# A change to a kernel

A Trainium2 kernel in raw Bass. Each change is traced through the code before it is run; then its result is given, and at the end why.

## The inputs

From the reference program:

~~~python
D_MODEL = 1024
BATCH = 1
SEQ = 128
DEPTH = 1
DEC_BATCH = 1
DEC_SEQ = 512
PAST_LEN = 128
GRID_W = 64
GLA_HEADS = 4
GLA_DK = D_MODEL // 16
GLA_DV = D_MODEL // 8
GLA_WIDTH = GLA_HEADS * GLA_DV
GATE_RANK = 16
GATE_NORM = 16.0
CHUNK = 64
POOL_WINDOWS = (2, 4, 8, 16)
POOL_GROUPS = 4
POOL_WIDTH = D_MODEL // 2
POOL_GC = POOL_WIDTH // POOL_GROUPS
MIX_WIDTH = GLA_WIDTH + POOL_WIDTH
N_EXPERTS = 16
CAPACITY_FACTOR = 2
D_FF_EXPERT = ((8 * D_MODEL // 3 + 127) // 128) * 128
SPLITS = (GLA_HEADS * GLA_DK, GLA_HEADS * GLA_DK, GLA_WIDTH, GLA_WIDTH, GATE_RANK, GATE_RANK, POOL_WIDTH)
IN_COLS = sum(SPLITS)
EPS = 1e-6
kernel_name = "hybrid_gla_pool_ecmoe_diffusion_step"
_drawn_inputs = setup_inputs
def setup_inputs(seed: int = 0) -> dict:
    key = jax.random.key(seed)
    ks = jax.random.split(key, 24)
    f32 = jnp.float32
    D = D_MODEL
    nrm = lambda k, shape, s: jax.random.normal(k, shape, f32) * s
    st_shape = (DEC_BATCH, DEPTH, GLA_HEADS, GLA_DK, GLA_DV)
    return {
        "x_prompt": nrm(ks[0], (BATCH, SEQ, D), 1.0),
        "x_sample": nrm(ks[1], (DEC_BATCH, DEC_SEQ, D), 1.0),
        "state_gla_fwd": nrm(ks[2], st_shape, 1.0),
        "state_gla_bwd": nrm(ks[3], st_shape, 1.0),
        "c": nrm(ks[4], (DEC_BATCH, D), 1.0),
        "c_ctx": nrm(ks[5], (D,), 1.0),
        "norm_mix_g": 1.0 + nrm(ks[6], (DEPTH, D), 0.02),
        "w_ada": nrm(ks[7], (DEPTH, D, 6 * D), 0.5 * D ** -0.5),
        "b_ada": nrm(ks[8], (DEPTH, 6 * D), 0.02),
        "w_in": nrm(ks[9], (DEPTH, D, IN_COLS), D ** -0.5),
        "w_a_up_f": nrm(ks[10], (DEPTH, GATE_RANK, GLA_HEADS * GLA_DK), GATE_RANK ** -0.5),
        "b_a_f": nrm(ks[11], (DEPTH, GLA_HEADS * GLA_DK), 0.1),
        "w_a_up_b": nrm(ks[12], (DEPTH, GATE_RANK, GLA_HEADS * GLA_DK), GATE_RANK ** -0.5),
        "b_a_b": nrm(ks[13], (DEPTH, GLA_HEADS * GLA_DK), 0.1),
        "gla_norm_g": 1.0 + nrm(ks[14], (DEPTH, GLA_DV), 0.02),
        "w_pool": nrm(ks[15], (DEPTH, POOL_GROUPS, POOL_GC, POOL_GC), POOL_GC ** -0.5),
        "pool_scale": 1.0 + nrm(ks[16], (DEPTH, POOL_WIDTH), 0.1),
        "w_out": nrm(ks[17], (DEPTH, MIX_WIDTH, D), MIX_WIDTH ** -0.5),
        "norm_ffn_g": 1.0 + nrm(ks[18], (DEPTH, D), 0.02),
        "w_router": nrm(ks[19], (DEPTH, D, N_EXPERTS), D ** -0.5),
        "w_e_gate": nrm(ks[20], (DEPTH, N_EXPERTS, D, D_FF_EXPERT), D ** -0.5),
        "w_e_up": nrm(ks[21], (DEPTH, N_EXPERTS, D, D_FF_EXPERT), D ** -0.5),
        "w_e_down": nrm(ks[22], (DEPTH, N_EXPERTS, D_FF_EXPERT, D), D_FF_EXPERT ** -0.5),
        "final_norm_g": 1.0 + nrm(ks[23], (D,), 0.02),
    }
def setup_inputs(seed=0):
    import zlib
    import numpy as np
    out = dict(_drawn_inputs(seed))
    spreads = {}
    factors = {'state_gla_fwd': 8.0,
     'state_gla_bwd': 8.0,
     'gla_norm_g': 8.0,
     'norm_ffn_g': 8.0,
     'final_norm_g': 2.905}
    for name, (base, spread) in spreads.items():
        noise = np.random.default_rng([zlib.crc32(name.encode()), seed]).standard_normal(out[name].shape)
        drawn = base * np.exp(spread * noise) if base else spread * noise
        out[name] = __import__('jax').numpy.asarray(drawn.astype(out[name].dtype))
    for name, factor in factors.items():
        out[name] = (out[name] * factor).astype(out[name].dtype)
    return out
~~~

## The kernel

This version passes the check below. Parts that the changes do not touch are left out, as marked.

~~~python
from contextlib import ExitStack
import concourse.bass as bass
from concourse import mybir
F32 = mybir.dt.float32
F32R = mybir.dt.float32r
U32 = mybir.dt.uint32
ALU = mybir.AluOpType
ACT = mybir.ActivationFunctionType
AX_X = mybir.AxisListType.X
P = 128
D = 1024
KD = D // P
L_LAT, L_CTX = 512, 128
T_LAT = L_LAT // P
TILES = T_LAT + 1
NTOK = L_LAT + L_CTX
LAT, CTX = 0, 1
HEADS, DK, DV, CHUNK = 4, 64, 128, 64
# ... lines 19 to 22 left out
EXPERTS = 16
# ... lines 24 to 27 left out
UNIT = 2048
RAW_SLOTS = 11
# ... lines 30 to 41 left out
PRE = [("ada", b, kh) for b in ADA_ORDER[2:] for kh in range(2)]
# ... lines 43 to 58 left out
W0_SLOT = 2
# ... lines 60 to 77 left out
def pre_split(n):
    if n < ADA0:
        return (split_count(n) - 1) % SPLIT
    return n - WOUT0
# ... lines 82 to 88 stand in the diff
def expert_units():
    order = [(kind, 0, q) for kind in ("gate", "up") for q in range(CH)]
    return order + [("down", ph, q) for ph in range(PHASES) for q in range(4)]
BODY = expert_units()
# ... lines 93 to 97 left out
GATE_BANKS, UP_BANKS, DOWN_BANKS = (0, 3, 1, 2, 4, 5), (6, 7, 0, 3, 1, 2), (4, 5)
# ... lines 99 to 102 left out
def build(nc, x_prompt, x_sample, state_fwd, state_bwd, c, c_ctx, norm_mix_g, w_ada, b_ada, w_in,
          w_a_up_f, b_a_f, w_a_up_b, b_a_b, gla_norm_g, w_pool, pool_scale, w_out, norm_ffn_g,
          w_router, w_e_gate, w_e_up, w_e_down, final_norm_g, consts, pos, y_prompt, y_sample,
          out_fwd, out_bwd):
    ctx = ExitStack()
    with ctx:
        base = (nc.sbuf_base + 63) // 64 * 64
        KB = 1024
        RAW = base
        HT = RAW + PRE_RING * UNIT * 4
        ST = HT + 40 * KB
        SPL = RAW + RAW_SLOTS * UNIT * 4
        DR = SPL + 2 * SPLIT * UNIT * 4
# ... lines 116 to 120 left out
        raw = at("raw", [P, RAW_SLOTS, UNIT], F32, RAW)
        ring = at("ring", [P, RING, EXP_UNIT], F32, RAW)
        w_hi = at("w_hi", [P, SPLIT, UNIT], F32R, SPL)
        w_lo = at("w_lo", [P, SPLIT, UNIT], F32R, SPL + SPLIT * UNIT * 4)
# ... lines 125 to 146 left out
        rstd = keep("rstd", [P, 20])
# ... lines 148 to 165 left out
        S = at("S", [P, 24, HP, DV], F32, ST)
        x2 = at("x2", [P, TILES, D], F32, ST)
        xn = at("xn", [P, TILES, D], F32, DR)
        ada_f = [at(f"ada_f{q}", [P, UNIT], F32, SPL + (q % 2 * SPLIT + q // 2) * UNIT * 4) for q in range(4)]
        ada_l = [at(f"ada_l{q}", [P, UNIT], F32, SPL + q * UNIT * 4) for q in range(2 * SPLIT)]
# ... lines 171 to 173 left out
        w0_hi = at("w0_hi", [P, UNIT], F32R, DR)
        w0_lo = at("w0_lo", [P, UNIT], F32R, DR + 8 * KB)
# ... lines 176 to 225 left out
        acc_sb = at("acc_sb", [P, TILES, D], F32, RAW)
        fin_g = at("fin_g", [P, D], F32, RAW + 20 * KB)
        fjunk = at("fjunk", [P, D], F32, RAW + 2 * EXP_UNIT * 4)
        ident = const[:, K_ID:K_ID + P]
# ... lines 230 to 233 left out
        psum = ctx.enter_context(nc.psum_tensor("bank", [P, 8, 512], F32))
        bank = [psum[:, n, :] for n in range(8)]
        def last_bank(t):
            b = (0, 2, 6, 4, 0)[t]
            return psum[:, b:b + 2, :].rearrange("p b n -> p (b n)")
# ... lines 239 to 242 left out
        def pre_place(n):
            slot = pre_slot(n)
            return ada_l[SPLIT_SLOTS.index(slot)] if slot in SPLIT_SLOTS else raw[:, slot, :]
# ... lines 246 to 264 left out
        def sem(name):
            return ctx.enter_context(nc.semaphore(name))
        vec_in, id_in, const_in, pos_in, w0_in = map(sem, ("vec_in", "id_in", "const_in", "pos_in", "w0_in"))
        pos_set, pos_ps, x_row, ada_used, scaled, w0_h, w0_l = map(sem, ("pos_set", "pos_ps", "x_row", "ada_used", "scaled", "w0_h", "w0_l"))
        tile_in = [sem(f"tile_in{t}") for t in range(TILES)]
        small_in, up_in, state_in, xs_out, x_back, fin_in = map(sem, ("small_in", "up_in", "state_in", "xs_out", "x_back", "fin_in"))
        raw_full = [sem(f"raw_full{n}") for n in range(RING)]
        ring_full = raw_full
        xg_in = [sem(f"xg_in{t}") for t in range(ROW_TILES)]
        acc_out, xn2_out, scattered, out_done, mod_in, q_set = map(sem, (
            "acc_out", "xn2_out", "scattered", "out_done", "mod_in", "q_set"))
        hi_done, lo_done, unit_used = map(sem, ("hi_done", "lo_done", "unit_used"))
        act_step, dve_step, pool_step = map(sem, ("act_step", "dve_step", "pool_step"))
        cleared, pool_turn = sem("cleared"), sem("pool_turn")
        vecT_ps, vecT_sb, cond_set, parts_set = map(sem, ("vecT_ps", "vecT_sb", "cond_set", "parts_set"))
        x_pos, x_sq, x_rt, x_norm = map(sem, ("x_pos", "x_sq", "x_rt", "x_norm"))
        xT_act, xT_dve = map(sem, ("xT_act", "xT_dve"))
        mod_row, mod_ps, mod_done, gate_ps, gate_out, gate_in, gatef_sb = map(sem, ("mod_row", "mod_ps", "mod_done", "gate_ps", "gate_out", "gate_in", "gatef_sb"))
        xT_ps, hl_done, hc_done, h_hi, h_lo = map(sem, ("xT_ps", "hl_done", "hc_done", "h_hi", "h_lo"))
        wza_h, wza_l, za_ps, za_sb = map(sem, ("wza_h", "wza_l", "za_ps", "za_sb"))
        la_ps, la_abs, la_exp, la_min, la_ln, la_done = map(sem, ("la_ps", "la_abs", "la_exp", "la_min", "la_ln", "la_done"))
        win_ps, evac_act, evac_dve = map(sem, ("win_ps", "evac_act", "evac_dve"))
        g_s1, g_exp, g_kst, g_attn, g_kstT, g_mask, g_kcopy, g_kv, g_kvs = map(sem, (
            "g_s1", "g_exp", "g_kst", "g_attn", "g_kstT", "g_mask", "g_kcopy", "g_kv", "g_kvs"))
        scan_done, o_ps, o_sq, o_rt, o_n = map(sem, ("scan_done", "o_ps", "o_sq", "o_rt", "o_n"))
        p_ps, p_sb, m_ps, m_hi, m_lo = map(sem, ("p_ps", "p_sb", "m_ps", "m_hi", "m_lo"))
        wo_ps, wo_ev, x2_sq, x2_rt, x2_n = map(sem, ("wo_ps", "wo_ev", "x2_sq", "x2_rt", "x2_n"))
        xt_ps, xt_act, xt_dve, lg_ps, wrt_set, brow_ps, brow_set = map(sem, (
            "xt_ps", "xt_act", "xt_dve", "lg_ps", "wrt_set", "brow_ps", "brow_set"))
        r_sub, r_exp, r_pr, r_prT = map(sem, ("r_sub", "r_exp", "r_pr", "r_prT"))
        ada_in = [sem(f"ada_in{q}") for q in range(4)]
        gate_bias, x2_rc = map(sem, ("gate_bias", "x2_rc"))
        primed = sem("primed")
        topk, idx_ps, idx_sb = map(sem, ("topk", "idx_ps", "idx_sb"))
        xe_t, xe_m, xe_done = map(sem, ("xe_t", "xe_m", "xe_done"))
        silu_done, hid_done, hT_done, y_done, gate_set = map(sem, ("silu_done", "hid_done", "hT_done", "y_done", "gate_set"))
        y_free = sem("y_free")
# ... lines 302 to 307 stand in the diff
            kind, b, kh = PRE[n]
            if kind == "ada":
                w, c0 = w_ada[0], b * 512
            elif kind == "win":
# ... lines 312 to 315 left out
        def expert_source(e, first, kind, ph, q):
            rows_ = slice(parts_in(kind, q)[0], parts_in(kind, q)[-1] + 1)
# ... lines 318 to 321 left out
        def ring_unit(j):
            kind, _, q = BODY[j]
# ... lines 324 to 338 left out
        def _(sp):
            def load(dst, src, done):
                sp.dma_start(dst, src).then_inc(done, 16)
            for row, v, n in ((V_C, c[0], KD), (V_CCTX, c_ctx, KD), (V_BADA, b_ada[0], 48), (V_GMIX, norm_mix_g[0], KD)):
                load(vecs[row:row + n, :], v.rearrange("(k p) -> k p", p=P), vec_in)
            for q in range(4):
                b, kh = ADA_ORDER[q // 2], q % 2
                load(ada_f[q].rearrange("p (k n) -> p k n", k=4), rows(w_ada[0, kh * 512:(kh + 1) * 512, b * 512:(b + 1) * 512]), ada_in[q])
            load(raw[:, W0_SLOT, :].rearrange("p (k n) -> p k n", k=4), rows(w_in[0, 0:512, WIN_BLOCKS[0]:WIN_BLOCKS[0] + 512]), w0_in)
            for n in LOADS:
                if n == NPRE - 1:
                    sp.wait_ge(g_s1, TILES)
                    for h in range(2):
                        sp.dma_start(gfab[64 * h:64 * h + 64, :], b_ada[0:1, 5 * D + 512 * h:5 * D + 512 * h + 512].broadcast_to([64, 512])).then_inc(gate_bias, 16)
                    for q in range(4):
                        sp.dma_start(gfc[32 * q:32 * q + 32, :], b_ada[0:1, 5 * D + 256 * q:5 * D + 256 * q + 256].broadcast_to([32, 256])).then_inc(gate_bias, 16)
                if n >= FRONT:
                    last = [q for q in range(n) if pre_slot(q) == pre_slot(n)]
                    if last and PRE[last[-1]][0] == "ada":
                        _, b, kh = PRE[last[-1]]
                        sp.wait_ge(ada_used, ada_count(b, kh))
                    elif last:
                        sp.wait_ge(lo_done, split_count(last[-1]))
# ... lines 362 to 368 stand in the diff
                    load(wza[:, :, :], rows(w_in[0, :, 1536:1568]), small_in)
                    load(wpool[:, :, :], w_pool[0].rearrange("g c d -> c g d"), small_in)
                    load(wrt[:, :, :], rows(w_router[0]), small_in)
                    load(const[:, P:K_COLS], consts[:, P:K_COLS], const_in)
            def expert_load(j, e, first):
                load(ring_unit(j), expert_source(e, first, *BODY[j]), ring_full[EXP_SLOTS[j % RING]])
            def fill(n):
                if n < 2:
                    sp.wait_ge(lo_done, split_count(max(pre_last(n), pre_last(n + 1))))
                elif n == 2:
                    sp.wait_ge(unit_used, NSPLIT)
                elif n == 8:
                    sp.wait_ge(x2_n, TILES)
                    sp.wait_ge(acc_out, 16 * (TILES + 1))
                elif n == 10:
                    sp.wait_ge(xn2_out, 16 * T_LAT)
                    sp.wait_ge(xn2_ctx, 16)
                    sp.wait_ge(xt_ps, 2 * TILES)
                    sp.wait_ge(lg_ps, TILES)
            for j in range(EXP_UNITS):
                if j < RING:
                    fill(j)
                else:
                    sp.wait_ge(unit_used, unit(j - RING, 0) + 1)
                expert_load(j, 0, 0)
            with sp.Fori(0, EXPERTS - 1) as i:
                for j in range(EXP_UNITS):
                    sp.wait_ge(unit_used, unit(j - RING + EXP_UNITS, i) + 1)
                    expert_load(j, i, 1)
            sp.wait_ge(unit_used, unit(RING + 1, EXPERTS - 1) + 1)
            sp.wait_ge(scattered, 32 * (EXPERTS - 1))
# ... lines 400 to 410 stand in the diff
            def step(ins):
                n[0] += 1
                ins.then_inc(pool_step, 1)
                pool.wait_ge(pool_step, n[0])
# ... lines 415 to 421 left out
            step(nc.gpsimd.memset(wup[:, :], 0.0))
# ... lines 423 to 462 left out
            for t in range(TILES):
                tok = slice(t * P, (t + 1) * P)
# ... lines 465 to 484 left out
            step(nc.gpsimd.tensor_copy(idx_f[:, :], idxS[:, 2 * EXPERTS - 2:2 * EXPERTS]))
            for h in range(2):
                step(nc.gpsimd.memset(iota[64 * h:64 * h + 64, 0, 0:1], float(h)))
            for q in range(4):
                step(nc.gpsimd.memset(iota[32 * q:32 * q + 32, 1, 0:1], float(q)))
            w = 1
            while w < P:
                for a in range(2):
                    step(nc.gpsimd.tensor_scalar(iota[:, a, w:2 * w], iota[:, a, 0:w], float(2 * w * (a + 1)), None, ALU.add))
# ... lines 494 to 498 left out
            def rows_of(i):
# ... lines 500 to 509 left out
                pool.wait_ge(y_done, 2 * i + 4)
# ... lines 511 to 515 left out
                        in_=y[:, :], in_offset=None,
                        compute_op=ALU.add).then_inc(scattered, 16)
                pool.wait_ge(scattered, 32 * i + 32)
                pool.sem_inc(y_free, 1)
            pool.wait_ge(acc_out, 16 * (TILES + 1))
# ... lines 521 to 526 stand in the diff
            def tokens(t):
                rows_ = slice(t * P, (t + 1) * P)
                act.dma_start(x_all[:, t, :], x_sample[0, rows_, :] if t < T_LAT else x_prompt[0]).then_inc(tile_in[t], 16)
            def step(ins):
                n[0] += 1
                ins.then_inc(act_step, 1)
                act.wait_ge(act_step, n[0])
            def high(u):
# ... lines 535 to 542 left out
                nc.scalar.copy(hi, raw[:, pre_slot(u), :]).then_inc(hi_done, 1)
# ... lines 544 to 552 left out
            nc.scalar.copy(vecT[:, :], bank[7][:, 0:V_ROWS]).then_inc(vecT_sb, 1)
# ... lines 554 to 556 left out
            step(nc.scalar.activation(rstd[:, TILES:TILES + 1], eps[:, :], ACT.Sqrt))
            def square(t):
# ... lines 559 to 561 left out
                nc.scalar.activation(rstd[:, t:t + 1], ss[:, t:t + 1], ACT.Sqrt, bias=eps[:, :], scale=1.0 / D).then_inc(x_rt, 1)
            def turned(t):
                act.wait_ge(xT_ps, 2 * t + 1)
                nc.scalar.copy(hT[:, 0:4, t * P:(t + 1) * P], bank[2 * (t % 2)][:, :].rearrange("p (k n) -> p k n", k=4)).then_inc(xT_act, 1)
            def mod_rows(b):
                q = place_of(b)
                act.wait_ge(ada_used, ada_count(b, 1))
                if q >= 2:
                    act.wait_ge(mod_ps, q - 1)
                nc.scalar.copy(modrow[:, q % 2, :], ada_bank(b)[:, :]).then_inc(mod_row, 1)
            def high_row(k):
                act.wait_ge(hl_done, k + 1)
                act.wait_ge(hc_done, k + 1)
                nc.scalar.copy(hT_part(0, k), hT[:, k, :]).then_inc(h_hi, 1)
            square(0)
            square(1)
            square(2)
            turned(0)
# ... lines 580 to 594 stand in the diff
            mod_rows(1)
            high(WIN0 + 1)
            mod_rows(3)
            for k in range(4, KD):
                high_row(k)
# ... lines 600 to 632 left out
            for t in range(TILES):
# ... lines 634 to 638 left out
                nc.scalar.copy(kst[t % 2][:, :, :], bank[6][:, :].rearrange("p (c t) -> p c t", c=4)).then_inc(g_kcopy, 1)
                mod_rows(ADA_FIRST + t)
# ... lines 641 to 643 left out
                for ch in range(2):
                    act.wait_ge(g_kv, 2 * t + ch + 1)
                    kv = bank[7 - ch][:, :].rearrange("p (a h v) -> p a h v", a=2, h=HP)
                    for direction in range(2):
                        slot = state_slot(t, ch, direction, False)
                        nc.scalar.copy(S[:, slot], kv[:, direction]).then_inc(g_kvs, 1)
                if t == TILES - 1:
                    mod_rows(9)
                    high(WOUT0)
            for t in range(TILES):
                act.wait_ge(p_ps, t + 1)
                nc.scalar.copy(pT[:, :, t * P:(t + 1) * P], bank[5 + t % 2][:, :].rearrange("p (g t) -> p g t", g=4)).then_inc(p_sb, 1)
            def mix_high(blocks, ctx_bank, done, unit_between=None):
# ... lines 657 to 663 left out
                for m, _ in blocks:
                    h = m % HEADS
                    nc.scalar.activation(mix[:, T_LAT, 0, mix_at(m), :], bank[ctx_bank][:, h * P:(h + 1) * P], ACT.Copy, scale=mix_scale(m)).then_inc(m_hi, 1)
            def o_squares(tiles):
# ... lines 668 to 673 left out
                cols = slice(tiles[0] * HEADS, tiles[-1] * HEADS + HEADS)
                nc.scalar.activation(rstd[:, cols], ss[:, cols], ACT.Sqrt, bias=eps[:, :], scale=1.0 / DV).then_inc(o_rt, 1)
            mix_high(POOL_MIX, POOL_CTX, 0)
            act.wait_ge(mod_ps, ADA_BLOCKS - 1)
            nc.scalar.copy(mrows[:, :], bank[6][0:48, 0:P]).then_inc(mod_row, 1)
# ... lines 679 to 686 left out
            def square_row(t):
# ... lines 688 to 690 left out
                nc.scalar.activation(rstd[:, t:t + 1], ss[:, t:t + 1], ACT.Sqrt, bias=eps[:, :], scale=1.0 / D).then_inc(x2_rt, 1)
            def turned_row(t, q):
# ... lines 693 to 695 left out
                nc.scalar.copy(xT[:, 4 * q:4 * q + 4, :], bank[4 + q][:, :].rearrange("p (k n) -> p k n", k=4)).then_inc(xt_act, 1)
# ... lines 697 to 707 left out
            nc.scalar.activation(rstd[:, TILES:TILES + 1], eps[:, :], ACT.Sqrt).then_inc(primed, 1)
            square_row(T_LAT)
            act.wait_ge(x2_rc, 1)
            nc.scalar.activation(xn2[:, T_LAT, :], x2[:, T_LAT, :], ACT.Copy, scale=rstd[:, T_LAT:TILES]).then_inc(x2_n, 1)
# ... lines 712 to 724 left out
            nc.scalar.activation(rstd[:, TILES:TILES + 1], eps[:, :], ACT.Sqrt).then_inc(f_sq, 1)
            act.wait_ge(f_sq, 1)
            for t in range(TILES):
                if t < ADDED:
                    act.wait_ge(f_add, t + 1)
                else:
                    act.wait_ge(own_ps, 2 * t + (2 if t < T_LAT else 4))
                nc.scalar.activation(fjunk[:, :], acc_sb[:, t, :] if t < ADDED else last_bank(t), ACT.Square,
                                     accum_out=ss[:, t:t + 1]).then_inc(f_sq, 1)
                act.wait_ge(f_sq, t + 2)
                nc.scalar.activation(rstd[:, t:t + 1], ss[:, t:t + 1], ACT.Sqrt, bias=eps[:, :], scale=1.0 / D).then_inc(f_rt, 1)
        @block.vector
        def _(dve):
            n = [0]
            def step(ins):
                n[0] += 1
                ins.then_inc(dve_step, 1)
                dve.wait_ge(dve_step, n[0])
# ... lines 743 to 747 left out
            def low(u):
                dve.wait_ge(hi_done, split_count(u))
                hi, lo = (w_hi[:, pre_split(u), :], w_lo[:, pre_split(u), :]) if pre_split(u) < SPLIT else (w_hix[:, :], w_lox[:, :])
                nc.vector.tensor_tensor(lo, raw[:, pre_slot(u), :], hi, ALU.subtract).then_inc(lo_done, 1)
# ... lines 752 to 757 left out
            def norm(t):
                dve.wait_ge(x_rt, t + 1)
                step(nc.vector.reciprocal(rstd[:, t:t + 1], rstd[:, t:t + 1]))
                nc.vector.tensor_scalar(xn[:, t, :], x_all[:, t, :], rstd[:, t:t + 1], None, ALU.mult).then_inc(x_norm, 1)
            def turned(t):
                dve.wait_ge(xT_ps, 2 * t + 2)
                nc.vector.tensor_copy(hT[:, 4:8, t * P:(t + 1) * P], bank[2 * (t % 2) + 1][:, :].rearrange("p (k n) -> p k n", k=4)).then_inc(xT_dve, 1)
            def mod_columns(b):
# ... lines 766 to 771 left out
                step(nc.vector.reduce_sum(modP[:, :, 0:2], q, AX_X))
                nc.vector.tensor_tensor(modT[:, 4 * b:4 * b + 4, :], modP[:, :, 0:2], bias, ALU.add).then_inc(mod_done, 1)
            dve.wait_ge(id_in, 16)
            nc.vector.tensor_copy(pos_sel[:, :, :], ident[0:8, 0:8].unsqueeze(2).broadcast_to([8, 8, GRID_W])).then_inc(pos_set, 1)
            nc.vector.reduce_sum(parts_of[:, :], ident.rearrange("p (j r) -> p r j", j=4)[:, 0:2, :], AX_X).then_inc(parts_set, 1)
            def scale_rows(half):
                ks = slice(4 * half, 4 * half + 4)
                dve.wait_ge(mod_done, 2 * half + 2)
                gm = vecT[:, V_GMIX + 4 * half:V_GMIX + 4 * half + 4].unsqueeze(2).broadcast_to([P, 4, 2])
                nc.vector.scalar_tensor_tensor(out=scaleA[:, ks, :], in0=modT[:, 8 + 4 * half:12 + 4 * half, :], scalar=1.0, in1=gm, op0=ALU.add, op1=ALU.mult).then_inc(
                    scaled if half == 0 else mod_done, 1)
                if half == 0:
# ... lines 784 to 786 left out
            def modulated(k):
                for s, lo, hi, done in ((LAT, 0, L_LAT, hl_done), (CTX, L_LAT, NTOK, hc_done)):
                    nc.vector.tensor_scalar(hT[:, k, lo:hi], hT[:, k, lo:hi], scaleA[:, k, s:s + 1],
                                            modT[:, k, s:s + 1], ALU.mult, ALU.add).then_inc(done, 1)
            def low_row(k):
                dve.wait_ge(h_hi, k + 1)
                nc.vector.tensor_tensor(hT_part(1, k), hT[:, k, :], hT_part(0, k), ALU.subtract).then_inc(h_lo, 1)
# ... lines 794 to 798 left out
            place(3)
            norm(2)
            turned(0)
            norm(3)
# ... lines 803 to 814 stand in the diff
            modulated(0)
            modulated(1)
            low_row(0)
# ... lines 818 to 823 stand in the diff
            nc.vector.tensor_tensor(wza_both[:, :, 2 * RANK:4 * RANK], wza[:, :, :], wza_hi[:, :, 0:2 * RANK], ALU.subtract).then_inc(wza_l, 1)
            mod_columns(1)
            low(WIN0 + 1)
            mod_columns(3)
# ... lines 828 to 837 left out
            for b in range(4):
# ... lines 839 to 851 left out
                if b == 1:
                    for t in range(TILES):
                        dve.wait_ge(la_ln, t + 1)
                        dve.wait_ge(la_min, t + 1)
                        nc.vector.tensor_tensor(la[:, t, :], la[:, t, :], lt[:, t, :], ALU.subtract).then_inc(la_done, 1)
                if b < 2:
                    low(WIN0 + 2 * b + 4)
            def gla_decays(t):
# ... lines 860 to 869 left out
                for a in range(2):
                    end = ebs[:, a].rearrange("p h (c t) -> p h c t", c=2)[:, :, :, CHUNK - 1 if a == 0 else 0]
                    part(nc.vector.tensor_copy(dec[:, t, a], end))
                    part(nc.vector.scalar_tensor_tensor(out=qds[:, a], in0=qk[:, 0], scalar=DK ** -0.5, in1=ebs[:, a], op0=ALU.mult, op1=ALU.mult))
                    part(nc.vector.tensor_tensor(kis[:, a], qk[:, 1], ens[:, a], ALU.mult))
                fence()
                for a in range(2):
                    ins = nc.vector.tensor_tensor(kss[:, a].rearrange("p h (c t) -> p (h c) t", c=2),
                                                  kis[:, a].rearrange("p h (c t) -> p (h c) t", c=2),
                                                  dec[:, t, a].rearrange("p h c -> p (h c)").unsqueeze(2).broadcast_to([P, 4, CHUNK]), ALU.mult)
# ... lines 880 to 883 left out
            def scores(t):
# ... lines 885 to 887 left out
                for par in range(2):
                    part(nc.vector.tensor_tensor(scratch[par], bank[4 + par][:, :].rearrange("p (a h t) -> p a h t", a=2, h=HP), masks, ALU.mult))
                fence()
                for par in range(2):
                    ins = nc.vector.tensor_tensor(attn[:, t].rearrange("p (h q) t -> p h q t", q=2)[:, :, par], scratch[par][:, 0], scratch[par][:, 1], ALU.add)
# ... lines 893 to 898 left out
            def scan(t, ch, direction, signal=None):
                a, b = state_slot(t, ch, direction, True), state_slot(t, ch, direction, False)
                for hp in range(HP):
                    ins = nc.vector.scalar_tensor_tensor(out=S[:, b, hp, :], in0=S[:, a, hp, :], scalar=dec[:, t, direction, hp, ch:ch + 1],
                                                         in1=S[:, b, hp, :], op0=ALU.mult, op1=ALU.add)
# ... lines 904 to 927 left out
            nc.vector.scalar_tensor_tensor(out=scaleF[:, :, :], in0=modT[:, 32:40, :], scalar=1.0, in1=gf, op0=ALU.add, op1=ALU.mult).then_inc(mod_done, 1)
# ... lines 929 to 941 left out
            def mix_low(blocks, ctx_bank, done, unit_between=None):
                for q, (m, b) in enumerate(blocks):
                    dve.wait_ge(m_hi, done + q + 1)
                    nc.vector.scalar_tensor_tensor(out=mix[:, 0:T_LAT, 1, mix_at(m), :], in0=bank[b][:, :].rearrange("p (t n) -> p t n", t=T_LAT),
                                                   scalar=mix_scale(m), in1=mix[:, 0:T_LAT, 0, mix_at(m), :], op0=ALU.mult, op1=ALU.subtract).then_inc(m_lo, 1)
# ... lines 947 to 949 left out
                for m, _ in blocks:
                    h = m % HEADS
                    nc.vector.scalar_tensor_tensor(out=mix[:, T_LAT, 1, mix_at(m), :], in0=bank[ctx_bank][:, h * P:(h + 1) * P],
                                                   scalar=mix_scale(m), in1=mix[:, T_LAT, 0, mix_at(m), :], op0=ALU.mult, op1=ALU.subtract).then_inc(m_lo, 1)
            def o_norm(tiles, pair):
                dve.wait_ge(o_rt, pair + 1)
                cols = slice(tiles[0] * HEADS, tiles[-1] * HEADS + HEADS)
                step(nc.vector.reciprocal(rstd[:, cols], rstd[:, cols]))
                for t in tiles:
# ... lines 959 to 962 left out
                    nc.vector.tensor_tensor(on[:, t], on[:, t], proj[:, t, 3, :].rearrange("p (h v) -> p h v", h=HEADS), ALU.mult).then_inc(o_n, 1)
# ... lines 964 to 971 left out
            for st in (LAT, CTX):
                nc.vector.tensor_tensor(wrtS[:, st], wrt[:, :, :], scaleF[:, :, st].unsqueeze(2).broadcast_to([P, KD, EXPERTS]), ALU.mult).then_inc(wrt_set, 1)
# ... lines 974 to 977 left out
            def residual(t, half):
                cols = slice(half * 512, half * 512 + 512)
                if t < T_LAT:
                    dve.wait_ge(wo_ps, 2 * t + half + 1)
                else:
                    dve.wait_ge(unit_used, split_count(WOUT0 + 2 * half + 1))
                step(nc.vector.tensor_tensor(wtmp[:, :], bank[2 * (t % 2) + half][:, :], gate_a[:, CTX if t == T_LAT else LAT, cols], ALU.mult))
                nc.vector.tensor_tensor(x2[:, t, cols], x2[:, t, cols], wtmp[:, :], ALU.add).then_inc(wo_ev, 1)
                dve.wait_ge(wo_ev, 2 * t + half + 1)
            def norm2(t):
                dve.wait_ge(x2_rt, t + 1)
                step(nc.vector.reciprocal(rstd[:, t:t + 1], rstd[:, t:t + 1]))
                nc.vector.tensor_scalar(xn2[:, t, :], x2[:, t, :], rstd[:, t:t + 1], None, ALU.mult).then_inc(x2_n, 1)
# ... lines 991 to 995 left out
            def less_max(t):
# ... lines 997 to 999 left out
                nc.vector.tensor_scalar(pr[:, t, :], lg, prm[:, t:t + 1], None, ALU.subtract).then_inc(r_sub, 1)
            def share(t):
                dve.wait_ge(r_exp, t + 1)
                step(nc.vector.reciprocal(prs[:, t:t + 1], prs[:, t:t + 1]))
                nc.vector.tensor_scalar(pr[:, t, :], pr[:, t, :], prs[:, t:t + 1], None, ALU.mult).then_inc(r_pr, 1)
# ... lines 1005 to 1035 left out
            def rows_tile(i, t):
# ... lines 1037 to 1040 left out
                nc.vector.tensor_tensor(xe[:, t], xe[:, t], mtab[:, 2 + st, :].unsqueeze(2).broadcast_to([P, CH, TOK]), ALU.mult).then_inc(xe_m, 1)
# ... lines 1042 to 1053 left out
            for r in range(CAP_LAT // 8):
# ... lines 1055 to 1057 left out
                if r == 2:
                    dve.wait_ge(x2_rt, TILES)
                    nc.vector.reciprocal(rstd[:, T_LAT:TILES], rstd[:, T_LAT:TILES]).then_inc(x2_rc, 1)
# ... lines 1061 to 1075 left out
            step(nc.vector.tensor_copy(gif[:, CAP_LAT:SLOTS], gi[:, CAP_LAT:SLOTS]))
            step(nc.vector.tensor_scalar(gif[:, CAP_LAT:SLOTS], gif[:, CAP_LAT:SLOTS], float(L_LAT), None, ALU.add))
# ... lines 1078 to 1092 left out
            def activated(k, i):
# ... lines 1094 to 1098 left out
                nc.vector.tensor_tensor(sg[:, k, :], sg[:, k, :], bank[UP_BANKS[k]][:, 0:GCOLS], ALU.mult).then_inc(hid_done, 1)
# ... lines 1100 to 1103 left out
            def weigh(i, last):
# ... lines 1105 to 1107 left out
                nc.vector.scalar_tensor_tensor(out=yab[:, :], in0=bank[DOWN_BANKS[0]][:, :], scalar=gate_cur[:, 0:1], in1=gfab[:, :], op0=ALU.mult, op1=ALU.mult).then_inc(y_done, 1)
                nc.vector.scalar_tensor_tensor(out=yc[:, :], in0=bank[DOWN_BANKS[1]][:, 0:256], scalar=gate_cur[:, 1:2], in1=gfc[:, :], op0=ALU.mult, op1=ALU.mult).then_inc(y_done, 1)
                if not last:
                    dve.wait_ge(y_done, 2 * i + 4)
# ... lines 1112 to 1130 left out
            dve.sem_inc(y_done, 2)
# ... lines 1132 to 1134 left out
            def gathered(t):
                dve.wait_ge(tile_in[t], 32)
                dve.wait_ge(own_ps, 2 * t + 2)
                nc.vector.tensor_tensor(acc_sb[:, t, :], acc_sb[:, t, :], last_bank(t), ALU.add).then_inc(f_add, 1)
            def final(t):
                dve.wait_ge(f_rt, t + 1)
# ... lines 1141 to 1152 stand in the diff
            def product(out, xh, xl, wh, wl, first, last):
                nc.tensor.matmul(out, xh, wh, start=first, stop=False)
                nc.tensor.matmul(out, xh, wl, start=False, stop=False)
                return nc.tensor.matmul(out, xl, wh, start=False, stop=last)
# ... lines 1157 to 1166 left out
            nc.tensor.transpose(bank[7][:, 0:V_ROWS], vecs[:, :], ident[0:V_ROWS, 0:V_ROWS]).then_inc(vecT_ps, 1)
# ... lines 1168 to 1193 left out
            def ada_turn(b):
                p = place_of(b)
                pe.wait_ge(mod_row, p + 1)
                if 1 <= p < ADA_FIRST:
                    pe.wait_ge(mod_done, p)
                for j in range(4):
                    last = nc.tensor.transpose(turn_bank(b)[:, j * P:(j + 1) * P], modrow[:, p % 2, j * P:(j + 1) * P], ident)
                last.then_inc(mod_ps, 1)
            def turn_tile(t):
                pe.wait_ge(x_norm, t + 1)
                if t == 1:
                    pe.wait_ge(x_row, T_LAT)
                for q in range(2):
                    if t >= 2:
                        pe.wait_ge(xT_act if q == 0 else xT_dve, t - 1)
# ... lines 1209 to 1214 stand in the diff
            ada(0, 0)
            ada(0, 1)
            turn_tile(0)
            ada(2, 0)
            turn_tile(1)
            pe.wait_ge(vecT_sb, 1)
# ... lines 1221 to 1229 stand in the diff
                    pe.wait_ge(wza_l, 1)
                    pe.wait_ge(mod_row, ADA_FIRST)
                for cols, out in ((slice(0, L_LAT), bank[5][0:SLOTS, :]), (slice(L_LAT, NTOK), bank[6][0:SLOTS, 0:P])):
                    nc.tensor.matmul(out, wza_both[:, kk, :], hT_part(0, kk)[:, cols], start=kk == 0, stop=False)
                    last = nc.tensor.matmul(out, wza_hi[:, kk, :], hT_part(1, kk)[:, cols], start=False, stop=kk == KD - 1)
# ... lines 1235 to 1244 left out
            def first_block(kk, wh, wl):
                pe.wait_ge(h_hi, kk + 1)
                pe.wait_ge(h_lo, kk + 1)
                for t in range(TILES):
                    tok = slice(t * P, (t + 1) * P)
# ... lines 1250 to 1252 left out
            w0 = [w[:, :].rearrange("p (k n) -> p k n", k=4) for w in (w0_hi, w0_lo)]
            pe.wait_ge(w0_h, 1)
            pe.wait_ge(w0_l, 1)
            first_block(0, *w0)
            first_block(1, *w0)
            ada(1, 0)
# ... lines 1259 to 1264 stand in the diff
            ada_turn(3)
            for kk in range(4):
                decay_rows(kk)
            split_ready(WIN0 + 1)
# ... lines 1269 to 1271 left out
            def gla_1(t):
# ... lines 1273 to 1280 left out
                for cq in range(4):
                    nc.tensor.transpose(bank[2][:, cq * P:(cq + 1) * P], proj[:, t, 0, cq * P:(cq + 1) * P], ident)
# ... lines 1283 to 1285 left out
            for b in range(1, 4):
                for kh in range(2):
# ... lines 1288 to 1290 left out
                    for t in range(TILES):
                        tok = slice(t * P, (t + 1) * P)
# ... lines 1293 to 1308 left out
            def gla_2(t):
# ... lines 1310 to 1313 left out
                for a in range(2):
                    for h in range(HEADS):
                        hp, r = h // 2, slice(h % 2 * DK, h % 2 * DK + DK)
# ... lines 1317 to 1321 left out
                for cc in range(4):
                    last = nc.tensor.transpose(bank[6][:, cc * P:(cc + 1) * P], kstT[s][:, cc, :], ident)
                last.then_inc(g_kstT, 1)
            def gla_3(t):
                s = t % 2
                pe.wait_ge(g_kcopy, t + 1)
                for q in range(4):
                    for ch in range(2):
                        rows_ = slice(ch * CHUNK, (ch + 1) * CHUNK)
# ... lines 1331 to 1358 left out
            ada_turn(9)
# ... lines 1360 to 1363 left out
            for m, _ in POOL_MIX:
# ... lines 1365 to 1368 left out
            nc.tensor.transpose(bank[6][0:48, 0:P], modT[:, 16:40, :].rearrange("p k s -> p (k s)"), ident).then_inc(mod_ps, 1)
            def o_rows(t):
                for hp in range(HP):
# ... lines 1372 to 1374 left out
                    for a in range(2):
                        for ch in range(2):
                            tok = slice(ch * CHUNK, (ch + 1) * CHUNK)
                            for par in range(2):
                                r = slice(par * DK, par * DK + DK)
# ... lines 1380 to 1393 left out
            def mixed(t, half, kh, ks):
                u = WOUT0 + 2 * half + kh
                if t == 0:
                    split_ready(u)
                turned_over = t == 0 and half == 0
                start = kh == int(turned_over)
                if t >= 2 and start and ks[0] == 0:
                    pe.wait_ge(wo_ev, 2 * (t - 2) + half + 1)
                wh, wl = parts(u, 4)
                for k in ks:
                    kk = 4 * kh + k
                    last = product(bank[2 * (t % 2) + half][:, :], mix[:, t, 0, mix_at(kk), :], mix[:, t, 1, mix_at(kk), :], wh[:, k, :], wl[:, k, :],
# ... lines 1406 to 1411 left out
            def turn_row(t):
                pe.wait_ge(x2_n, t + 1)
                for q in range(2):
# ... lines 1415 to 1419 left out
                    for k in range(4):
                        last = nc.tensor.transpose(bank[4 + q][:, k * P:(k + 1) * P], xn2[:, t, (4 * q + k) * P:(4 * q + k + 1) * P], ident)
                    last.then_inc(xt_ps, 1)
            def logits(t):
# ... lines 1424 to 1429 left out
                    pe.wait_ge(xt_dve, t + 1)
                else:
                    pe.wait_ge(xt_act, t + 2)
                out = bank[7][:, t * EXPERTS:(t + 1) * EXPERTS]
# ... lines 1434 to 1442 stand in the diff
                last = nc.tensor.matmul(bank[6][0:2, 0:EXPERTS], modT[:, 24 + k, :], wrt[:, k, :], start=k == 0, stop=k == KD - 1)
            last.then_inc(brow_ps, 1)
            pe.wait_ge(o_n, 2)
            pe.wait_ge(m_hi, 2 * HEADS)
            mixed(0, 0, 1, every)
            pe.wait_ge(o_n, T_LAT)
            for m, b in HEAD_MIX:
                if b == 7:
                    pe.wait_ge(o_n, TILES)
                for t in range(T_LAT):
                    last = nc.tensor.transpose(bank[b][:, t * P:(t + 1) * P], on[:, t, m, :], ident)
                last.then_inc(m_ps, 1)
            for m, _ in HEAD_MIX:
                last = nc.tensor.transpose(bank[HEAD_CTX][:, m * P:(m + 1) * P], on[:, T_LAT, m, :], ident)
# ... lines 1457 to 1481 left out
            for t in range(T_LAT):
                last = nc.tensor.transpose(bank[6][0:EXPERTS, t * P:(t + 1) * P], pr[:, t, :], ident)
# ... lines 1484 to 1486 left out
            def turn_table(out, table):
                return nc.tensor.transpose(out, table, ident[0:EXPERTS, 0:EXPERTS])
# ... lines 1489 to 1491 left out
            def turn_probs():
                pe.wait_ge(r_pr, TILES)
                nc.tensor.transpose(bank[7][0:EXPERTS, P:2 * P], pr[:, T_LAT, :], ident).then_inc(r_prT, 1)
            def turn_results():
# ... lines 1496 to 1502 left out
                for h in range(2):
                    last = nc.tensor.matmul(bank[6][64 * h:64 * h + 64, :], parts_of[:, LAT:LAT + 1].broadcast_to([P, 64]), modrow[:, h, :], start=True, stop=True)
                last.then_inc(gate_ps, 1)
                for q in range(4):
# ... lines 1507 to 1517 stand in the diff
            def into(j, k):
                kind, _, c = BODY[j]
                ph, t = HALVES[k]
                b = GATE_BANKS[k] if kind == "gate" else UP_BANKS[k]
# ... lines 1522 to 1525 left out
            def down(j, i):
                kind, ph, q = BODY[j]
                w = ring_unit(j)
                for n, c in enumerate(parts_in(kind, q)):
                    first, stop = ph == 0 and c == 0, ph == PHASES - 1 and c == DC - 1
                    for h in range(2):
                        for t in range(2):
                            r = 64 * h + 32 * t
                            nc.tensor.matmul(bank[DOWN_BANKS[0]][r:r + 32, :], hidT[:, ph, t, c, :], w[:, n, 512 * h:512 * h + 512], start=first, stop=stop)
                    for g in range(4):
                        last = nc.tensor.matmul(bank[DOWN_BANKS[1]][32 * g:32 * g + 32, 0:256], hidT[:, ph, 2, c, :], w[:, n, 256 * g:256 * g + 256], start=first, stop=stop)
                last.then_inc(unit_used, 1)
            def gate_free(k, i):
                if i == 0:
                    return
                if GATE_BANKS[k] in DOWN_BANKS:
                    pe.wait_ge(y_done, 2 * i + 1 + DOWN_BANKS.index(GATE_BANKS[k]))
                else:
                    pe.wait_ge(hid_done, 6 * (i - 1) + UP_BANKS.index(GATE_BANKS[k]) + 1)
            def up_free(k, i):
                if UP_BANKS[k] in GATE_BANKS:
                    pe.wait_ge(silu_done, 6 * i + GATE_BANKS.index(UP_BANKS[k]) + 1)
                elif i == 0:
                    pe.wait_ge(y_done, 2)
                else:
# ... lines 1551 to 1559 stand in the diff
                            if t == 0:
                                if j == 2:
                                    turn_rows(2, 4)
                                if j == 5:
# ... lines 1564 to 1599 left out
                for j in range(2 * CH, EXP_UNITS):
                    _, ph, q = BODY[j]
                    if q == 0:
                        pe.wait_ge(hT_done, 6 * i + 3 * ph + 9)
                    if j == 2 * CH:
                        pe.wait_ge(silu_done, 6 * i + 6)
                        pe.wait_ge(y_done, 2 * i + 2)
# ... lines 1607 to 1610 left out
            def last_rows(t):
# ... lines 1612 to 1614 left out
                if t == TILES - 1:
                    pe.wait_ge(f_add, 1)
                if t >= ADDED:
                    pe.wait_ge(tile_in[t], 32)
                    if b in DOWN_BANKS:
# ... lines 1620 to 1626 stand in the diff
                        nc.tensor.matmul(bank[b + half], own[r, t, :], yab[r, :], start=t < ADDED, stop=True).then_inc(own_ps, 1)
                        continue
                    for q in (half, half + 2):
                        last = nc.tensor.matmul(bank[b + q // 2][:, q % 2 * 256:q % 2 * 256 + 256], own[32 * q:32 * q + 32, t, :], yc[32 * q:32 * q + 32, :], start=False, stop=half == 1)
                        last.then_inc(own_ps, 1)
                    pe.wait_ge(own_ps, 2 * t + 2 * half + 2)
# ... lines 1633 to 1676 left out
~~~

## The check

Each version is built for the chip and then run in the instruction-level simulator with its race detector on. The run must end, and the outputs must be finite and agree with the reference within bounds. A version can fail by a data race, a semaphore race, a deadlock, NaN or inf, wrong values, a read of memory that it has not written, or a refusal by the build. The simulator fills memory that was never written with NaN and refuses most reads of bytes that still belong to an earlier tile.

## Change 1, to the kernel above

~~~diff
--- before.py
+++ after.py
@@ -82,7 +82,7 @@
 def slot_user(n):
     users = [q for q in range(n) if PRE[q][0] != "ada" and pre_split(q) == pre_split(n)]
     return users[-1] if users else None
-ADDED = 2
+ADDED = 4
 EXP_SLOTS = (0, 1, 8, 9, 10, 11, 4, 7, 5, 6, 2, 3)
 V_C, V_CCTX, V_BADA, V_GMIX, V_GFFN, V_GGLA, V_PSC, V_ROWS = 0, 8, 16, 64, 72, 80, 81, 85
 K_ID, K_TRIF, K_TRIB, K_POOL, K_COLS = 0, 128, 256, 384, 384 + 8 * 128
@@ -302,6 +302,7 @@
         xn2_ctx = sem("xn2_ctx")
         gate_half, up_half = map(sem, ("gate_half", "up_half"))
         f_sq, f_rt, f_done, f_add, own_ps, own_set = map(sem, ("f_sq", "f_rt", "f_done", "f_add", "own_ps", "own_set"))
+        f_rc, f_pool = map(sem, ("f_rc", "f_pool"))
         def rows(ap):
             return ap.rearrange("(k p) n -> p k n", p=P)
         def pre_source(n):
@@ -362,7 +363,7 @@
                     elif pre_slot(n) in SPLIT_SLOTS:
                         sp.wait_ge(unit_used, split_count(split_user(pre_slot(n))))
                     else:
-                        sp.wait_ge(w0_l, 1)
+                        sp.wait_ge(w0_l, 2)
                 load(pre_place(n).rearrange("p (k n) -> p k n", k=4), pre_source(n),
                      raw_full[pre_slot(n)])
                 if n == FRONT - 1:
@@ -400,11 +401,17 @@
             for t in range(TILES):
                 load(acc_sb[:, t, :], acc_dram[t * P:(t + 1) * P, :], tile_in[t])
             sp.dma_start(fin_g[:, :], final_norm_g.unsqueeze(0).broadcast_to([P, D])).then_inc(fin_in, 16)
-            for t in range(TILES):
-                sp.wait_ge(f_done, t + 1)
-                dst = y_sample[0, t * P:(t + 1) * P, :] if t < T_LAT else y_prompt[0]
-                load(dst, acc_sb[:, t, :], out_done)
-            sp.wait_ge(out_done, 16 * TILES)
+            for t in (1, 2, 0, 3):
+                if t == 0:
+                    sp.wait_ge(f_pool, 1)
+                else:
+                    sp.wait_ge(f_done, t)
+                load(y_sample[0, t * P:(t + 1) * P, :], acc_sb[:, t, :], out_done)
+            for half in range(2):
+                cols = slice(half * 512, half * 512 + 512)
+                sp.wait_ge(f_done, T_LAT + half)
+                load(y_prompt[0][:, cols], acc_sb[:, T_LAT, cols], out_done)
+            sp.wait_ge(out_done, 16 * (TILES + 1))
         @block.gpsimd
         def _(pool):
             n = [0]
@@ -521,6 +528,12 @@
             pool.sem_inc(y_free, 1)
             with pool.Fori(0, EXPERTS - 1) as i:
                 rows_of(i)
+            pool.wait_ge(fin_in, 16)
+            pool.wait_ge(f_add, 1)
+            pool.wait_ge(f_rc, 1)
+            n[0] += 2 * (EXPERTS - 1)
+            step(nc.gpsimd.tensor_scalar(acc_sb[:, 0, :], acc_sb[:, 0, :], rstd[:, 0:1], None, ALU.mult))
+            nc.gpsimd.tensor_tensor(acc_sb[:, 0, :], acc_sb[:, 0, :], fin_g[:, :], ALU.mult).then_inc(f_pool, 1)
         @block.scalar
         def _(act):
             n = [0]
@@ -580,15 +593,21 @@
             square(3)
             turned(1)
             mod_rows(0)
+            def first_high(half):
+                cols = slice(half * (UNIT // 2), (half + 1) * (UNIT // 2))
+                nc.scalar.copy(w0_hi[:, cols], raw[:, W0_SLOT, cols]).then_inc(w0_h, 1)
             square(4)
+            mod_rows(2)
             turned(2)
             act.wait_ge(w0_in, 16)
-            nc.scalar.copy(w0_hi[:, :], raw[:, W0_SLOT, :]).then_inc(w0_h, 1)
-            mod_rows(2)
+            first_high(0)
             turned(3)
             turned(4)
-            for k in range(4):
-                high_row(k)
+            high_row(0)
+            high_row(1)
+            first_high(1)
+            high_row(2)
+            high_row(3)
             act.wait_ge(small_in, 48)
             nc.scalar.copy(wza_hi[:, :, 0:2 * RANK], wza[:, :, :]).then_inc(wza_h, 1)
             nc.scalar.copy(wza_both[:, :, 0:2 * RANK], wza[:, :, :]).then_inc(wza_h, 1)
@@ -803,12 +822,15 @@
             turned(1)
             mod_columns(0)
             norm(4)
+            def first_low(half):
+                cols = slice(half * (UNIT // 2), (half + 1) * (UNIT // 2))
+                dve.wait_ge(w0_h, half + 1)
+                nc.vector.tensor_tensor(w0_lo[:, cols], raw[:, W0_SLOT, cols], w0_hi[:, cols], ALU.subtract).then_inc(w0_l, 1)
             turned(2)
-            turned(3)
-            dve.wait_ge(w0_h, 1)
-            nc.vector.tensor_tensor(w0_lo[:, :], raw[:, W0_SLOT, :], w0_hi[:, :], ALU.subtract).then_inc(w0_l, 1)
             mod_columns(2)
             scale_rows(0)
+            first_low(0)
+            turned(3)
             turned(4)
             dve.wait_ge(xT_act, TILES)
             dve.wait_ge(xT_dve, TILES)
@@ -818,6 +840,7 @@
             modulated(2)
             low_row(1)
             modulated(3)
+            first_low(1)
             low_row(2)
             low_row(3)
             dve.wait_ge(wza_h, 2)
@@ -1141,12 +1164,19 @@
                 step(nc.vector.reciprocal(rstd[:, t:t + 1], rstd[:, t:t + 1]))
                 if t < ADDED:
                     dve.wait_ge(f_add, t + 1)
-                nc.vector.scalar_tensor_tensor(out=acc_sb[:, t, :], in0=acc_sb[:, t, :] if t < ADDED else last_bank(t), scalar=rstd[:, t:t + 1],
-                                               in1=fin_g[:, :], op0=ALU.mult, op1=ALU.mult).then_inc(f_done, 1)
+                    nc.vector.scalar_tensor_tensor(out=acc_sb[:, t, :], in0=acc_sb[:, t, :], scalar=rstd[:, t:t + 1], in1=fin_g[:, :],
+                                                   op0=ALU.mult, op1=ALU.mult).then_inc(f_done, 1)
+                    return
+                for half in range(2):
+                    cols = slice(half * 512, half * 512 + 512)
+                    nc.vector.scalar_tensor_tensor(out=acc_sb[:, t, cols], in0=last_bank(t)[:, cols], scalar=rstd[:, t:t + 1], in1=fin_g[:, cols],
+                                                   op0=ALU.mult, op1=ALU.mult).then_inc(f_done, 1)
             dve.wait_ge(fin_in, 16)
             for t in range(ADDED):
                 gathered(t)
-            for t in range(TILES):
+            dve.wait_ge(f_rt, 1)
+            nc.vector.reciprocal(rstd[:, 0:1], rstd[:, 0:1]).then_inc(f_rc, 1)
+            for t in range(1, TILES):
                 final(t)
         @block.tensor
         def _(pe):
@@ -1209,6 +1239,10 @@
                     for k in range(4):
                         last = nc.tensor.transpose(bank[2 * (t % 2) + q][:, k * P:(k + 1) * P], xn[:, t, (4 * q + k) * P:(4 * q + k + 1) * P], ident)
                     last.then_inc(xT_ps, 1)
+            def idle_products(n, b):
+                for _ in range(n):
+                    nc.tensor.matmul(bank[b][:, 0:P], ident, ident, start=True, stop=True)
+            idle_products(20, 0)
             for t in range(T_LAT):
                 pos_rows(t)
             pe.wait_ge(cond_set, 1)
@@ -1221,9 +1255,10 @@
             ada_turn(0)
             ada(2, 1)
             turn_tile(2)
+            ada_turn(2)
             turn_tile(3)
-            ada_turn(2)
             turn_tile(4)
+            idle_products(12, 4)
             def decay_rows(kk):
                 if kk == 0:
                     pe.wait_ge(wza_h, 2)
@@ -1259,6 +1294,8 @@
             ada(1, 1)
             ada(3, 0)
             ada(3, 1)
+            pe.wait_ge(w0_h, 2)
+            pe.wait_ge(w0_l, 2)
             first_block(2, *w0)
             ada_turn(1)
             first_block(3, *w0)
@@ -1434,9 +1471,6 @@
                 for k in range(KD):
                     nc.tensor.matmul(out, xT[:, k, :], wrtS[:, st, k, :], start=k == 0, stop=False)
                 nc.tensor.matmul(out, ident[0:2, st:st + 1].broadcast_to([2, P]), brow[:, :], start=False, stop=True).then_inc(lg_ps, 1)
-            def idle_products(n):
-                for _ in range(n):
-                    nc.tensor.matmul(bank[2][:, 0:P], ident, ident, start=True, stop=True)
             every = range(4)
             pe.wait_ge(mod_done, ADA_SPLIT + 1)
             for k in range(KD):
@@ -1507,11 +1541,11 @@
                     last = nc.tensor.matmul(bank[7][32 * q:32 * q + 32, 0:256], parts_of[:, CTX:CTX + 1].broadcast_to([P, 32]),
                                             modrow[:, q // 2, q % 2 * 256:q % 2 * 256 + 256], start=True, stop=True)
                 last.then_inc(gate_ps, 1)
-            idle_products(24)
+            idle_products(24, 2)
             turn_row(T_LAT)
             turn_rows(0, 1)
             logits(T_LAT)
-            idle_products(10)
+            idle_products(10, 2)
             turn_probs()
             def loaded(j, i):
                 pe.wait_ge(ring_full[EXP_SLOTS[j % RING]], ring_need(j, i))
@@ -1551,9 +1585,9 @@
                     pe.wait_ge(hid_done, 6 * (i - 1) + k + 1)
             def expert(i, first):
                 if first:
-                    idle_products(5)
+                    idle_products(5, 2)
                     turn_rows(1, 2)
-                    idle_products(8)
+                    idle_products(8, 2)
                     for t in range(ROW_TILES):
                         pe.wait_ge(xe_done, t + 1)
                         for j in range(CH - 1):
@@ -1620,7 +1654,7 @@
                         pe.wait_ge(y_done, 2 * EXPERTS + 2)
                     for half in range(2):
                         nc.tensor.matmul(bank[b + half], ident, acc_sb[:, t, half * 512:half * 512 + 512], start=True, stop=False)
-                pe.wait_ge(y_done, 2 * EXPERTS + (1 if t < T_LAT else 2))
+                pe.wait_ge(y_done, 2 * EXPERTS + (1 if t < T_LAT and b not in DOWN_BANKS else 2))
                 for half in range(2):
                     r = slice(64 * half, 64 * half + 64)
                     if t < T_LAT:
~~~

### Trace

1. The hunks in order.
- `ADDED` 2→4: tiles 2 and 3 join the DVE add path (banks 6/7, 4/5).
- New semaphores `f_rc`, `f_pool`.
- SP: `w0_l` threshold 1→2.
- SP: stores run in order 1, 2, 0, 3, then tile 4 in two halves; `out_done` 16*(TILES+1).
- Pool: final scaling of `acc_sb[:, 0, :]`.
- ACT: `w0_hi` written in two halves, `mod_rows(2)` earlier.
- DVE: `w0_lo` in two halves, `mod_columns(2)`/`scale_rows(0)` ahead of `turned(3)`.
- DVE tail: tile 4 in halves, tile 0 reduced to a reciprocal.
- PE: `idle_products` takes a bank; 20 products in bank 0 and 12 in bank 4; `ada_turn(2)` before `turn_tile(3)`; extra w0 waits; `y_done` threshold for tile 3.

2. Do the new halves of w0 land on live `xn` bytes? `xn` starts at DR with 4 KiB per tile. `w0_hi` half 0 covers tile 0, half 1 tile 1; `w0_lo` at DR+8 KB covers tile 2 in half 0 and tile 3 in half 1. ACT's `first_high(0)` follows `turned(2)`, which waited `xT_ps` ≥ 5, so tiles 0 and 1 (increments 1 to 4) are transposed. DVE's `first_low(0)` follows its `turned(2)`, `xT_ps` ≥ 6, so tile 2 is finished. `first_low(1)` follows `turned(4)`, `xT_ps` ≥ 10, covering tile 3. All four overlays are ordered.

3. Consumers of the halves. Columns 0:1024 are k = 0, 1 and 1024:2048 are k = 2, 3 of the `k=4` view. `first_block(0)` and `(1)` sit behind waits of 1; `pe.wait_ge(w0_h, 2)` and `(w0_l, 2)` precede `first_block(2)`. DVE waits `w0_h` at `half + 1`. ACT has waited `w0_in` 16 before half 0. SP refills the raw slot only at `w0_l` 2, after both reads by DVE, each of which waited for ACT's read.

4. Does the front deadlock? ACT runs turned(1), mod_rows(0), square(4), mod_rows(2), turned(2). `mod_rows(2)` needs `ada(2, 1)`; PE reaches that after `ada_turn(0)`, which needs `mod_row` 1 from the earlier `mod_rows(0)`. PE then does turn_tile(2) (`xT_act`, `xT_dve` ≥ 1, `x_norm` ≥ 3), and `ada_turn(2)`: `mod_row` 2 and, with p = 1, `mod_done` 1 from `mod_columns(0)`. DVE issues that before `norm(4)`, so it is not behind anything PE still owes. DVE `turned(2)` needs 6, then `mod_columns(2)` needs the turn PE makes next, then `scale_rows(0)` waits `mod_done` 2, which columns 0 and 2 supply. `first_low(0)` needs ACT past its `turned(2)`. turn_tile(3) needs `xT_dve` 2; turn_tile(4) needs 3, supplied by `turned(2)`. There is no cycle.

5. The second half: ACT runs high_row(0), high_row(1), first_high(1), high_row(2). DVE runs modulated 0 and 1, low_row(0), modulated(2), low_row(1), modulated(3), first_low(1). `first_high(1)` needs `hl_done`/`hc_done` 2, already issued; `first_low(1)` needs only that copy. SP's longer wait cannot close a loop, since none of these printed steps waits for a load issued after FRONT; `small_in` is waited later on ACT.

6. Idle products in bank 0: `ident` was already an operand of the transpose of `vecs`, so its arrival precedes them. They stand before `pos_rows`, `ada` and `turn_tile(0)`, and TensorE's matmuls complete in order by the Trainium skill's tensor-engine page, so later starts overwrite cleanly.

7. Idle products in bank 4: could DVE still be reading `turn_bank(2)` there? `turn_tile(4)` orders only `turned(2)`, not `mod_columns(2)`, so that read may be in flight. The body of `turn_bank` is left out. The printed wait `if 1 <= p < ADA_FIRST: pe.wait_ge(mod_done, p)` drains the previous turn each time, which fits one shared bank for the early turns, and `ada_turn(1)` runs in the middle of the first block's five tile accumulators. Decay rows occupy banks 5 and 6, so the five most naturally are 0 to 4, keeping the turns out of bank 4. The ada banks of 0 and 2 are drained by `mod_row` ≥ 2 before that point, and `x_row` covers the position rows. This stays probable rather than closed.

8. Tail on PE. Tile 3 uses banks 4/5, which `weigh` reads with both `y_done` increments. Its `start` is now True and the wait is 2*16+2 = 34, so both reads are over. Tiles 0 to 2 wait 33, enough for `yab`; tile 2's banks 6/7 are not in `DOWN_BANKS`, and lines 1612 to 1614 are left out. Tile 4 reuses banks 0/1 after `f_add` 1, the add of tile 0, and is the only one taking `acc_sb` through the identity.

9. Counts: `own_ps` reaches 8 after four tiles, 12 after tile 4; `gathered(3)` waits 8, ACT waits 2*4+4 = 12. ACT squares `acc_sb` for t < 4 after `f_add` t+1. `f_done` goes 1, 2, 3 for tiles 1 to 3, then 4 and 5 for the halves; SP waits 1, 2, 3, 4, 5. Six stores give `out_done` 96, which equals 16*6. The DVE write of `acc_sb[4]` comes after PE's read, through `own_ps` 12 and `f_rt` 5.

10. Pool on tile 0. The square reads `acc_sb[0]` before Sqrt increments `f_rt`; DVE waits `f_rt` 1, takes the reciprocal and increments `f_rc`; Pool waits `f_rc`, `f_add` and `fin_in`. Both operations use SBUF only, so the GpSimd ban on PSUM is met; elementwise fp32 with a [P, 1] scalar needs only native partitions. The first carries `step`, the second `f_pool`, which SP waits.

11. Is `n[0] += 2 * (EXPERTS - 1)` right? `step` then waits the base plus 30 plus 1. A base too high would hang, too low would let the wait pass early. The body of `rows_of` at lines 500 to 509 is left out; two scatters per trip (32 on `scattered`) agree with two index steps, over 15 trips. Nothing printed contradicts it.

12. Weighing: no printed line gives a fault. The riskiest new accesses are the bank 4 idle products and the in-place Pool scaling; the latter is closed by `pool.wait_ge(f_rc, 1)`, the former rests on the single-turn-bank reading of the `mod_done` wait. The forecast is that the version passes.

Verdict before the run: it passes the check (chance of passing: 84 in 100).

### Result

The version passed the check.

## Why change 1 passed

A near version failed with a data race:

~~~text
PsumBankConflict: PSUM bank conflict (core 0): PE WRITE(bank) and the earlier DVE READ(bank) both use PSUM bank 5, partitions 0-31, and nothing orders them: the earlier instruction is DVE instruction #725 and engine PE is only synchronized with DVE instructions through #724.
[cut]
~~~

From that version to this one:

~~~diff
--- before.py
+++ after.py
@@ -1655,5 +1655,5 @@
                     for half in range(2):
                         nc.tensor.matmul(bank[b + half], ident, acc_sb[:, t, half * 512:half * 512 + 512], start=True, stop=False)
-                pe.wait_ge(y_done, 2 * EXPERTS + (1 if t < T_LAT else 2))
+                pe.wait_ge(y_done, 2 * EXPERTS + (1 if t < T_LAT and b not in DOWN_BANKS else 2))
                 for half in range(2):
                     r = slice(64 * half, 64 * half + 64)
~~~

The change could most easily have broken at tile 3 in `last_rows`. Raising `ADDED` to 4 takes tile 3 out of `if t >= ADDED`, and with that it loses `pe.wait_ge(y_done, 2 * EXPERTS + 2)`. `last_bank(3)` starts at bank 4, so half 0 writes bank 4 and half 1 writes bank 5. Those are `DOWN_BANKS`: `weigh` reads bank 4 for `yab` and bank 5 for `yc`, each with one increment of `y_done`.

A threshold of 2*16 + 1 = 33 covers the `yab` read alone. The near version kept 33 for every tile below `T_LAT`. Its message names a PE write and a DVE read of bank 5, partitions 0-31, with PE synchronized through #724 and the read at #725. Likely #724 is the `yab` instruction, #725 the `yc` one, and the write tile 3's half 1.

The line `(1 if t < T_LAT and b not in DOWN_BANKS else 2)` makes tile 3 wait for 34, so both reads are over. Tiles 0 to 2 use banks 0/1, 2/3 and 6/7, and 33 is enough for their `yab` operand.

The deciding rule comes from the message: two engines on one bank need an order. The Trainium skill's PSUM page asks the same and calls a collision a hardware error.

The trace in hindsight. The forecast was right. Step 8 decided it: tile 3 on banks 4/5, threshold 2*16+2 = 34, "so both reads are over".



Step 12 ranks the bank 4 idle products and the Pool scaling as riskiest, yet the near version broke at the wait that step 8 closed. Step 7 guessed at `turn_bank`, step 4 took p = 1 without a printed `ADA_ORDER`, and step 11 guessed at two steps per trip in the left-out body of `rows_of`. The pass shows that the simulator met no conflict or hang at these places; it does not confirm the guessed bodies, and it settles nothing about the chip.

To carry over. When a changed constant moves a loop trip out of a branch, list the waits it leaves behind, and check that the trip's remaining wait covers the last reader of every PSUM bank it writes, the second of a pair included.
